# A change to a kernel

A Trainium2 kernel in raw Bass. Each change is traced through the code before it is run; then its result is given, and at the end why.

## The inputs

From the reference program:

~~~python
D_MODEL = 2048
BATCH = 1
SEQ = 256
DEPTH = 1
DEC_BATCH = 8
DEC_SEQ = 1
PAST_LEN = 2048
PAGE_SIZE = 128
MIX_WIDTH = D_MODEL
RW_WIDTH = MIX_WIDTH // 2
RW_HEAD = 64
RW_HEADS = RW_WIDTH // RW_HEAD
RW_LORA_W = 64
RW_LORA_A = 64
RW_LORA_G = 160
RW_COLS = 3 * RW_WIDTH + RW_LORA_W + RW_LORA_A + RW_LORA_G
RW_SPLITS = (RW_WIDTH, 2 * RW_WIDTH, 3 * RW_WIDTH, 3 * RW_WIDTH + RW_LORA_W, 3 * RW_WIDTH + RW_LORA_W + RW_LORA_A)
RW_LNX_EPS = 64e-5
NSA_WIDTH = MIX_WIDTH - RW_WIDTH
NSA_DK = 64
NSA_HEADS = NSA_WIDTH // NSA_DK
NSA_KV_HEADS = 4
NSA_GROUP = NSA_HEADS // NSA_KV_HEADS
NSA_KV = NSA_KV_HEADS * NSA_DK
CMP_STRIDE = 16
CMP_BLOCK = 2 * CMP_STRIDE
CMP_HID = 128
SLC_BLOCK = 64
SLC_RATIO = SLC_BLOCK // CMP_STRIDE
N_SEL = 16
WINDOW = 512
NSA_QBLK = 64
NSA_SPLITS = tuple(NSA_WIDTH + i * NSA_KV for i in range(7))
NSA_COLS = NSA_WIDTH + 6 * NSA_KV + 3 * NSA_HEADS
IN_COLS = RW_COLS + NSA_COLS
MEM_TOKENS = 256
X_HEADS = 4
X_HEAD_DIM = 128
~~~

The reference program's inputs, by name, type and shape:

~~~text
x_prompt: float32 [1, 256, 2048]
x_sample: float32 [8, 1, 2048]
mem_prompt: float32 [1, 256, 2048]
state_rwkv_shift: float32 [8, 3360]
state_rwkv_wkv: float32 [8, 16, 64, 64]
cache_cmp_k: float32 [160, 128, 4, 64]
cache_cmp_v: float32 [160, 128, 4, 64]
cache_slc_k: float32 [160, 128, 4, 64]
cache_slc_v: float32 [160, 128, 4, 64]
cache_win_k: float32 [8, 512, 4, 64]
cache_win_v: float32 [8, 512, 4, 64]
cache_mem_k: float32 [8, 256, 4, 128]
cache_mem_v: float32 [8, 256, 4, 128]
page_table: int32 [8, 16]
norm_mix_g: float32 [2048]
w_in: float32 [2048, 5968]
rw_mu: float32 [3360]
rw_w0: float32 [1024]
rw_w2: float32 [64, 1024]
rw_a0: float32 [1024]
rw_a2: float32 [64, 1024]
rw_g2: float32 [160, 1024]
rw_k_k: float32 [1024]
rw_k_a: float32 [1024]
rw_r_k: float32 [16, 64]
rw_lnx_g: float32 [1024]
rw_lnx_b: float32 [1024]
cmp_w1: float32 [2, 32, 64, 128]
cmp_b1: float32 [2, 128]
cmp_w2: float32 [2, 128, 64]
nsa_norm_g: float32 [1024]
w_out: float32 [2048, 2048]
norm_x_g: float32 [2048]
mem_norm_g: float32 [2048]
xq: float32 [2048, 512]
xk: float32 [2048, 512]
xv: float32 [2048, 512]
xo: float32 [512, 2048]
norm_ffn_g: float32 [2048]
peer_wq: float32 [2048, 2048]
peer_sub_keys: float32 [8, 2, 128, 128]
peer_u: float32 [16384, 2048]
peer_v: float32 [16384, 2048]
norm_f_g: float32 [2048]
~~~

## The kernel

This version passes the check below. Parts that the changes do not touch are left out, as marked.

~~~python
from contextlib import ExitStack
import numpy as np
import concourse.bass as bass
from concourse import mybir
ALU = mybir.AluOpType
ACT = mybir.ActivationFunctionType
AX = mybir.AxisListType.X
F32 = mybir.dt.float32
U32 = mybir.dt.uint32
I32 = mybir.dt.int32
BF16 = mybir.dt.bfloat16
ds = bass.DynSlice
P = 128
D = 2048
KC = D // P
TP, TS = 256, 8
T = TP + TS
RWC = 27
C_R, C_K, C_V, C_WA, C_G = 0, 8, 16, 24, 25
C_Q, C_KC, C_VC, C_KS, C_VS, C_KW, C_VW, C_GL = 27, 35, 37, 39, 41, 43, 45, 47
NCH = 48
CH = 32
NB = TP // CH
NCB = TP // 16 - 1
N_PHYS = 160
PG = 16
NCS = 127
NBLK = 33
RING = 4
# ... lines 30 to 50 left out
    def put(name, v, rows=P):
# ... lines 52 to 81 left out
        def sb(st, name, shape, dt=F32):
            names[0] += 1
            return st.enter_context(nc.sbuf_tensor(f"{name}_{names[0]}", shape, dt))
        def sem(name):
            names[0] += 1
            return top.enter_context(nc.semaphore(f"{name}_{names[0]}"))
        ps = top.enter_context(nc.psum_tensor("ps", [P, 8, 512], F32))
        con = sb(top, "con", [P, NCON])
        vec = sb(top, "vec", [P, NVEC])
        def cst(name, rows=P):
            a, n = CON[name]
            return con[0:rows, a:a + n]
# ... lines 94 to 96 left out
        ident, ones, bones = cst("ident"), cst("ones"), cst("bones")
        dve_step, act_step, pool_step = sem("dve_step"), sem("act_step"), sem("pool_step")
        steps = {"dve": 0, "act": 0, "pool": 0}
        def link(eng, ins):
            steps["dve"] += 1
            ins.then_inc(dve_step, 1)
            eng.wait_ge(dve_step, steps["dve"])
# ... lines 104 to 222 left out
        g.sb = sb
        g.sem = sem
        g.ps = ps
        g.cst = cst
        g.vcol = vcol
        g.ident = ident
        g.ones = ones
        g.bones = bones
        g.link = link
# ... lines 232 to 253 left out
                uT = sb(s3, "uT", [P, NCH, T])
# ... lines 255 to 270 left out
            wv = sb(st, "wv", [P, KC, 512])
# ... lines 272 to 294 left out
    nc, d, ps = g.nc, g.d, g.ps
# ... lines 296 to 324 left out
    nc, ps = g.nc, g.ps
# ... lines 326 to 339 left out
def rwkv(g, uT, cat):
    nc, d, ps, sb, sem, link, alink = g.nc, g.d, g.ps, g.sb, g.sem, g.link, g.alink
    ident, vcol, cst = g.ident, g.vcol, g.cst
    g.loads([(d["o_shift"], uT[:, 0:RWC, TP - 1:T])])
    with ExitStack() as st:
# ... lines 345 to 349 left out
        with ExitStack() as s1:
# ... lines 351 to 358 left out
            with nc.Block() as block:
# ... lines 360 to 379 left out
                def _(act):
# ... lines 381 to 384 left out
                    for m in range(8):
# ... lines 386 to 388 left out
                        act.activation(gg[:, m, :], ps[:, 3 * (m % 2) + 2, 0:T], ACT.Copy).then_inc(s_sig, 1)
# ... lines 390 to 460 left out
def rwkv_prompt(g, uT, kp, b_, sg, tmp, rt, y):
    nc, d, ps, sb, sem, link, alink = g.nc, g.d, g.ps, g.sb, g.sem, g.link, g.alink
    ident, cst = g.ident, g.cst
    r, kk, v = uT[:, 0:8, 0:TP], uT[:, 8:16, 0:TP], uT[:, 16:24, :]
    bt, kt = b_[:, :, 0:TP], kp[:, :, 0:TP]
    with ExitStack() as st:
        pc = sb(st, "pc", [P, NB, 8])
        state = sb(st, "state", [P, NB + 1, 8, 64])
# ... lines 469 to 471 left out
        with nc.Block() as block:
            @block.vector
            def _(dve):
# ... lines 475 to 484 left out
                dve.tensor_tensor(kt, e, kt, ALU.mult).then_inc(s_x, 1)
# ... lines 486 to 489 left out
            def _(act):
                act.wait_ge(s_cum, 1)
                act.activation(e, cum, ACT.Exp, scale=DECAY).then_inc(s_e, 1)
                act.wait_ge(s_x, 1)
                act.activation(e, cum, ACT.Exp, scale=-DECAY).then_inc(s_e, 1)
                act.wait_ge(s_x, 2)
                act.activation(e, t2, ACT.Exp, scale=DECAY).then_inc(s_e, 1)
# ... lines 497 to 499 left out
        with nc.Block() as block:
# ... lines 501 to 512 left out
            def _(dve):
                for m in range(8):
                    dve.wait_ge(s_mm, m + 1)
                    dve.tensor_tensor(y[:, m, 0:TP], ps[:, m % 4, 0:TP], y[:, m, 0:TP], ALU.add).then_inc(s_used, 1)
        g.loads([(d["o_pwkv"], state[:, NB, :, :])])
def rwkv_tile(g, tile, uT, bt, kt, v, pc, state, qT, y, spare):
    nc, ps, sb, sem, link = g.nc, g.ps, g.sb, g.sem, g.link
    ident, cst = g.ident, g.cst
    tok = slice(tile * P, (tile + 1) * P)
    tri = cst("tri")
    with ExitStack() as st:
        rows4 = sb(st, "rows4", [P, 4, 8, P])
        w = sb(st, "w", [P, 16, P])
        at = sb(st, "at", [P, 4, 8, 64])
        s_tr, s_cp = sem("rows_turned"), sem("rows_copied")
        with nc.Block() as block:
            @block.tensor
            def _(pe):
                for m in range(8):
                    if m >= 4:
                        pe.wait_ge(s_cp, m - 3)
                    for n, src in enumerate((uT[:, 8 + m, tok], bt[:, m, tok], kt[:, m, tok], v[:, m, tok])):
                        mm = pe.transpose(ps[:, m % 4, n * P:(n + 1) * P], src, ident)
                    mm.then_inc(s_tr, 1)
            @block.vector
            def _(dve):
                for m in range(8):
                    dve.wait_ge(s_tr, m + 1)
                    dve.tensor_copy(rows4[:, :, m, :], ps[:, m % 4, :].rearrange("p (n c) -> p n c", n=4)
                                    ).then_inc(s_cp, 1)
# ... lines 543 to 555 left out
        with nc.Block() as block:
            @block.tensor
            def _(pe):
                def step(n, grp, B, b0):
                    heads = heads_of(grp)
                    if n == 0:
                        for i, (m, h) in enumerate(heads):
                            rows = slice(64 * h, 64 * h + 64)
                            arm = uT[rows, m:m + 9:8, tok]
                            half = slice(256 * (i % 2), 256 * (i % 2) + 256)
# ... lines 566 to 603 left out
                    else:
                        for i, (m, h) in enumerate(heads):
                            rows = slice(64 * h, 64 * h + 64)
                            for c in range(4):
                                tk = slice(CH * c, CH * c + CH)
# ... lines 609 to 621 left out
            def _(dve):
                def answer(n, grp, B, b0, count):
                    def wide(x):
                        return x.rearrange("p i t -> p (i t)")
                    if n == 0:
                        strict = tri[:, 0:P].unsqueeze(1).broadcast_to([P, 2, P])
                        incl = tri[:, P:2 * P].unsqueeze(1).broadcast_to([P, 2, P])
                        for i2 in range(2):
# ... lines 630 to 635 left out
                            last = dve.tensor_tensor(B["rk"][:, 0, two, :], bankk[:, :, 0, :], incl, ALU.mult)
                    elif n == 1:
# ... lines 638 to 641 left out
                        last = dve.tensor_copy(wide(B["nv"][:, 0, :, :]), ps[:, b0 + 1, 0:256])
                    elif n < 10:
                        q = (n - 2) // 2
                        a, b = q % 2, (q + 1) % 2
                        if n % 2 == 0:
                            if q < 3:
                                dve.tensor_copy(wide(B["xs"][:, b, :, :]), ps[:, b0 + 1, :])
                            last = dve.tensor_copy(wide(B["ms"][:, b, :, :]), ps[:, b0, :])
                        else:
                            dve.wait_ge(s_v, count - 1)
                            last = dve.tensor_tensor(wide(B["rs"][:, b, :, :]), ps[:, b0 + 2, :],
                                                     wide(B["rs"][:, a, :, :]), ALU.add)
                    elif n == 10:
                        last = dve.tensor_copy(wide(w[:, 4 * grp:4 * grp + 4, :]), ps[:, b0 + 3, :])
                    elif n == 11:
                        m2 = slice(2 * grp, 2 * grp + 2)
                        dve.tensor_tensor(qT[:, m2, tok], ps[:, b0, 0:256].rearrange("p (m t) -> p m t", m=2),
                                          uT[:, m2, tok], ALU.add)
                        last = dve.tensor_copy(y[:, m2, tok], ps[:, b0 + 1, 0:256].rearrange("p (m t) -> p m t", m=2))
                    else:
                        m2 = slice(2 * grp, 2 * grp + 2)
                        for h in range(2):
                            rows = slice(64 * h, 64 * h + 64)
                            eye = ident[rows, rows].unsqueeze(1).broadcast_to([64, 2, 64])
                            for c in range(4):
                                last = dve.tensor_tensor(at[rows, c, m2, :], ps[rows, b0 + c, 0:P].rearrange(
                                    "p (m j) -> p m j", m=2), eye, ALU.add)
                    last.then_inc(s_v, 1)
                count = 0
                for two in range(2):
                    for n in range(STEPS):
                        for k in range(2):
                            dve.wait_ge(s_pe, count + 1)
                            answer(n, 2 * two + k, bufs[k], 4 * k, count)
                            count += 1
        s_st, s_ev = sem("state_mm"), sem("state_new")
# ... lines 678 to 705 stand in the diff
    ident = g.ident
    with ExitStack() as st:
        S = sb(st, "S", [P, 64, 64])
        big = sb(st, "big", [P, 64, 64])
        vs = sb(st, "vs", [P, 6, 64])
        packed = sb(st, "packed", [P, 6, TS, 8])
        sa = sb(st, "sa", [P, 64])
        yr = sb(st, "yr", [P, 64])
        s_in, s_pk, s_tr, s_cp, s_y, s_yt, s_out = (sem(n) for n in (
            "st_in", "packed", "turned", "rows", "y_rows", "y_turned", "st_out"))
        with nc.Block() as block:
            @block.sync
            def _(sp):
                sp.dma_start(S[:, :, :].rearrange("p i j -> p (i j)"), d["wkv"]).then_inc(s_in, 16)
                sp.wait_ge(s_y, 1)
                sp.dma_start(d["o_swkv"], S[:, :, :].rearrange("p i j -> p (i j)")).then_inc(s_out, 16)
                sp.wait_ge(s_out, 16)
            @block.tensor
            def _(pe):
# ... lines 725 to 731 left out
                mm.then_inc(s_tr, 1)
# ... lines 733 to 738 left out
            def _(dve):
# ... lines 740 to 743 left out
                dve.wait_ge(s_tr, 1)
                dve.tensor_copy(vs[:, :, :].rearrange("p n c -> p (n c)"), ps[:, 0, 0:384]).then_inc(s_cp, 1)
                dve.wait_ge(s_cp, 2)
# ... lines 747 to 759 left out
                dve.tensor_reduce(yr[:, :], big[:, :, :], AX, ALU.add).then_inc(s_y, 1)
# ... lines 761 to 764 left out
            def _(act):
                act.wait_ge(s_cp, 1)
                act.activation(vs[:, 5, :], vs[:, 5, :], ACT.Exp, scale=DECAY).then_inc(s_cp, 1)
def nsa_prompt(g, uT, cat):
    nc, d, ps, sb, sem, link = g.nc, g.d, g.ps, g.sb, g.sem, g.link
    ident, cst, vcol = g.ident, g.cst, g.vcol
    with ExitStack() as st:
        vnat = sb(st, "vnat", [P, 2, 2, 256])
        gates = sb(st, "gates", [P, 2, 48])
        kcb = sb(st, "kcb", [P, 2, NCB])
        vcb = sb(st, "vcb", [NCB, 4, 64])
        with ExitStack() as s1:
# ... lines 777 to 779 left out
            s_in, s_sg, s_mm, s_cp, s_h = (sem(n) for n in ("np_in", "np_gates", "np_mm", "np_copied", "np_hid"))
            with nc.Block() as block:
# ... lines 782 to 819 left out
                def _(act):
                    act.activation(uT[0:48, C_GL, :], uT[0:48, C_GL, :], ACT.Sigmoid).then_inc(s_sg, 1)
                    for kv in range(2):
                        act.wait_ge(s_mm, 4 + kv)
                        for h in range(2):
                            act.activation(hid[:, kv, h, :, :],
                                           ps[:, 3 + 2 * kv + h, 0:2 * NCB].rearrange("p (a c) -> p a c", a=2),
                                           ACT.Gelu_apprx_tanh, bias=vcol("b1", kv)).then_inc(s_h, 1)
                @block.vector
                def _(dve):
                    for n in range(2):
                        dve.wait_ge(s_mm, n + 1)
                        dve.tensor_copy(vnat[:, n, :, :].rearrange("p t c -> p (t c)"), ps[:, n, :])
                    dve.wait_ge(s_mm, 3)
                    dve.tensor_copy(gates[:, :, :].rearrange("p t c -> p (t c)"), ps[:, 2, 0:96])
                    dve.wait_ge(s_mm, 6)
# ... lines 836 to 843 stand in the diff
        s_pad, s_sc, s_m, s_nm, s_ex, s_p, s_tr, s_pt, s_pv, s_o = (sem(n) for n in (
            "padded", "scores", "masked", "maxima", "exps", "weights", "turned", "turned_copied", "products", "taken"))
        with nc.Block() as block:
            @block.tensor
            def _(pe):
# ... lines 849 to 867 stand in the diff
                    pair = u // 2
                    if h == 0 and pair >= 2:
                        pe.wait_ge(s_o, pair - 1)
                    kc = (2 * p + h) * 64
# ... lines 872 to 884 stand in the diff
                pv(N - 1)
            @block.vector
# ... lines 887 to 911 stand in the diff
                    dst = gates_p[:, t, :].rearrange("p (h n) -> p h n", n=3)
                    dve.tensor_copy(dst[:, :, 0:2], src[:, :, 1:3])
                    dve.tensor_scalar(dst[:, :, 2], src[:, :, 0], cst("cvalid")[:, t:t + 1], None, ALU.mult)
                link(dve, dve.memset(S[:, :, 2, :], NEG))
                for u in range(N + 1):
                    if u < N:
                        first(u)
                    if u >= 1:
                        second(u - 1)
# ... lines 921 to 937 stand in the diff
                    act.activation(cat[:, 8 + 4 * p + gq, t * P:(t + 1) * P], ps[:, 6 + pair % 2, 0:P],
                                   ACT.Copy).then_inc(s_o, 1)
                for u in range(N + 2):
                    if u < N:
                        exps(u)
                    if 1 <= u <= N:
                        copy(u - 1)
                    if u >= 3 and u % 2 == 1:
                        take((u - 3) // 2)
def nsa_sample(g, uT, cat):
    nc, d, ps, sb, sem, link, alink = g.nc, g.d, g.ps, g.sb, g.sem, g.link, g.alink
    ident, ones, cst, vcol = g.ident, g.ones, g.cst, g.vcol
    PW = 2 * P
    with ExitStack() as st:
        free = uT[:, 0:RWC, :].rearrange("p c t -> p (c t)")
        Q = free[:, 0:16 * P]
        vcb = sb(st, "vcb", [P, 8, 256])
# ... lines 955 to 986 left out
        with ExitStack() as s1:
# ... lines 988 to 998 left out
            with nc.Block() as block:
                @block.sync
                def _(sp):
                    sp.dma_start(w1[:, :, :, :], d["cmp_w1"]).then_inc(s_in, 16)
                    sp.dma_start(w2[:, :, :], d["cmp_w2"]).then_inc(s_in, 16)
                    for b in range(TS):
                        if b >= 2:
                            sp.wait_ge(s_done, b - 1)
                        with sp.Fori(0, PG) as j:
                            page = sp.value_load(ptab[0:1, ds(j + b * PG, 1)], min_val=0, max_val=N_PHYS - 1)
# ... lines 1009 to 1012 left out
                def _(pe):
                    pe.wait_ge(s_in, 32)
                    for b in range(TS):
                        pe.wait_ge(s_pg[b % 2], 16 * PG * (b // 2 + 1))
# ... lines 1017 to 1054 left out
                def _(act):
                    for m in range(2 * TS):
                        act.wait_ge(s_lh, 2 * m + 1)
                        act.activation(lo[:, :], ps[:, 5, :], ACT.Copy).then_inc(s_lo, 1)
                        act.wait_ge(s_hs, m + 1)
                        act.activation(hid[:, :, :], hs[:, :, :], ACT.Gelu_apprx_tanh, bias=vcol("b1", m % 2)
                                       ).then_inc(s_hid, 1)
                @block.vector
                def _(dve):
                    for m in range(2 * TS):
                        dve.wait_ge(s_lh, 2 * m + 2)
                        dve.wait_ge(s_lo, m + 1)
                        dve.tensor_tensor(hs[:, :, :], ps[:, 6, :].rearrange("p (k c) -> p k c", k=4)[:, :, 1:P],
                                          lo[:, :].rearrange("p (k c) -> p k c", k=4)[:, :, 0:NCS], ALU.add
                                          ).then_inc(s_hs, 1)
                        dve.wait_ge(s_cb, m + 1)
                        if m % 2 == 0:
                            if m >= 2:
                                dve.wait_ge(s_c, m // 2)
                            dve.tensor_copy(kcb[:, :, :], ps[:, 7, 0:256].rearrange("p (a c) -> p a c", a=2)[:, :, 0:NCS]
                                            ).then_inc(s_cbc, 1)
                        else:
# ... lines 1077 to 1088 stand in the diff
            with nc.Block() as block:
# ... lines 1090 to 1101 stand in the diff
                    dve.tensor_copy(wk[:, :, :, 0], uT[:, C_KW:C_KW + 2, TP:T].rearrange("p a b -> p b a")
                                    ).then_inc(s_new, 1)
                @block.tensor
                def _(pe):
                    pe.wait_ge(s_new, 1)
                    for b in range(TS):
                        for p in range(2):
                            pe.matmul(ps[:, 5, :], q_of(p, b), wk[:, b, p, :],
                                      start=(b == 0 and p == 0), stop=(b == TS - 1 and p == 1))
                            pe.matmul(ps[:, 6, 0:1], q_of(p, b), uT[:, C_KS + p, TP + b:TP + b + 1],
                                      start=(b == 0 and p == 0), stop=(b == TS - 1 and p == 1))
        A_W, A_C, A_N, A_E = 2048, 2560, 2560 + NCS, 2560 + P
        W = sb(st, "W", [P, A_E])
        pT = sb(st, "pT", [P, 21, P])
        nm, sm, gr = (sb(st, n, [P, 3]) for n in ("nm", "sm", "gr"))
        with ExitStack() as s1:
            imp = sb(s1, "imp", [32, 4 * NBLK + 4])
            ims = sb(s1, "ims", [32, NBLK])
            wk2 = sb(s1, "wk2", [32, NBLK])
# ... lines 1121 to 1123 left out
            with nc.Block() as block:
                @block.vector
                def _(dve):
                    link(dve, dve.tensor_copy(W[:, A_C:A_C + NCS], ps[:, 4, 0:NCS]))
                    link(dve, dve.tensor_reduce(nm[:, 0:1], W[:, A_C:A_C + NCS], AX, ALU.max))
                    dve.tensor_scalar(nm[:, 0:1], nm[:, 0:1], -0.125, None, ALU.mult).then_inc(s_v, 1)
# ... lines 1130 to 1159 left out
                    dve.tensor_scalar(nm[:, 1:3], nm[:, 1:3], -0.125, None, ALU.mult).then_inc(s_v, 1)
# ... lines 1161 to 1169 left out
                def _(act):
                    act.wait_ge(s_v, 1)
                    act.activation(W[:, A_C:A_N], W[:, A_C:A_N], ACT.Exp, scale=0.125, bias=nm[:, 0:1],
                                   accum_out=sm[:, 0:1]).then_inc(s_a, 1)
                    act.wait_ge(s_v, 4)
                    act.activation(W[:, 0:A_W], W[:, 0:A_W], ACT.Exp, scale=0.125, bias=nm[:, 1:2],
                                   accum_out=sm[:, 1:2])
                    act.activation(W[:, A_N:A_E], W[:, A_N:A_E], ACT.Exp, scale=0.125, bias=nm[:, 1:2])
                    act.activation(W[:, A_W:A_C], W[:, A_W:A_C], ACT.Exp, scale=0.125, bias=nm[:, 2:3],
                                   accum_out=sm[:, 2:3]).then_inc(s_a, 1)
                @block.tensor
                def _(pe):
                    pe.wait_ge(s_v, 2)
                    pe.matmul(ps[0:32, 7, 0:NCS], cst("gsum"), W[:, A_C:A_N], start=True, stop=True).then_inc(s_p, 1)
                    pe.wait_ge(s_v, 3)
                    pe.matmul(ps[:, 7, P:P + NBLK], cst("gexp", 32), wk2[:, :], start=True, stop=True).then_inc(s_p, 1)
        with ExitStack() as s1:
            wv = sb(s1, "wv", [P, TS, 4, PW])
            diag = sb(s1, "diag", [P, 2, P])
# ... lines 1189 to 1194 stand in the diff
                @block.sync
# ... lines 1196 to 1209 stand in the diff
                    for n in range(2):
                        pe.matmul(ps[:, 6, n * P:(n + 1) * P], ones, diag[:, n, :], start=True, stop=True)
                    for n in range(21):
                        if n % 4 == 0 and n >= 8:
                            pe.wait_ge(s_cp, n // 4 - 1)
                        w = P if n < 20 else NCS
                        mm = pe.transpose(ps[0:w, (n // 4) % 2, (n % 4) * P:(n % 4 + 1) * P], W[:, n * P:n * P + w], ident)
                        if n % 4 == 3 or n == 20:
# ... lines 1218 to 1236 stand in the diff
                    link(dve, dve.tensor_scalar(diag[:, 1, :], ident, W[:, A_W:A_W + 1], None, ALU.mult))
                    dve.memset(W[:, A_W:A_W + 1], 0.0).then_inc(s_d, 1)
                    for n in range(6):
# ... lines 1240 to 1256 stand in the diff
                            src = o[rows, 64 * p:64 * p + 64].rearrange("q (b k e) -> q k e b", b=8, k=2)[:, h]
                            dve.tensor_copy(cat[rows, 8 + 4 * p:12 + 4 * p, TP:T], src)
def cross(g, memk, memv, xT, ring):
    nc, d, ps, sb, sem, link = g.nc, g.d, g.ps, g.sb, g.sem, g.link
    ident, cst = g.ident, g.cst
    SC = float(P) ** -0.5
    with ExitStack() as st:
        qx = sb(st, "qx", [P, 4, T])
        ox = sb(st, "ox", [P, 4, T])
        wo = sb(st, "wo", [P, 4, D])
        ck = sb(st, "ck", [P, TS, 4, TP])
        cv = sb(st, "cv", [P, TS, 2, 512])
# ... lines 1269 to 1279 left out
        S = sb(st, "S", [P, 9, TP])
        pT = sb(st, "pT", [P, 9, 2, P])
        mx, nm, sm, rs = (sb(st, n, [P, 9]) for n in ("mx", "nm", "sm", "rs"))
        s_q, s_sc, s_nm, s_ex, s_p, s_tr, s_cp, s_pv, s_o = (sem(n) for n in (
            "x_q", "x_scores", "x_max", "x_exp", "x_weights", "x_turned", "x_copied", "x_products", "x_taken"))
        with nc.Block() as block:
            @block.tensor
            def _(pe):
# ... lines 1288 to 1297 left out
                for u in range(9):
                    r = P if u < 8 else 32
                    pe.wait_ge(s_p, u + 1)
                    if u >= 2:
                        pe.wait_ge(s_cp, u - 1)
                    for m in range(2):
                        mm = pe.transpose(ps[:, 5 + u % 2, m * P:m * P + r], S[0:r, u, m * P:(m + 1) * P], ident[0:r, 0:r])
                    mm.then_inc(s_tr, 1)
                for u in range(8):
                    h = u // 2
                    pe.wait_ge(s_cp, u + 1)
                    if u >= 4:
                        pe.wait_ge(s_o, u - 3)
# ... lines 1311 to 1313 left out
                    mm.then_inc(s_pv, 1)
                pe.wait_ge(s_cp, 9)
# ... lines 1316 to 1320 left out
                mm.then_inc(s_pv, 1)
            @block.vector
            def _(dve):
# ... lines 1324 to 1326 left out
                for u in range(9):
# ... lines 1328 to 1331 left out
                    dve.tensor_scalar(nm[0:r, u:u + 1], mx[0:r, u:u + 1], -SC, None, ALU.mult).then_inc(s_nm, 1)
                for u in range(9):
# ... lines 1334 to 1336 left out
                    dve.tensor_scalar(S[0:r, u, :], S[0:r, u, :], rs[0:r, u:u + 1], None, ALU.mult).then_inc(s_p, 1)
                for u in range(9):
                    r = P if u < 8 else 32
                    dve.wait_ge(s_tr, u + 1)
                    dve.tensor_copy(pT[:, u, :, 0:r], ps[:, 5 + u % 2, 0:TP].rearrange("p (m t) -> p m t", m=2)[:, :, 0:r]
                                    ).then_inc(s_cp, 1)
                for u in range(8):
                    dve.wait_ge(s_pv, u + 1)
                    dve.tensor_copy(ox[:, u // 2, (u % 2) * P:(u % 2 + 1) * P], ps[:, u % 4, 0:P]).then_inc(s_o, 1)
                dve.wait_ge(s_pv, 9)
# ... lines 1347 to 1349 left out
            def _(act):
                for u in range(9):
                    r = P if u < 8 else 32
                    act.wait_ge(s_nm, min(2 * (u // 2) + 2, 9))
                    act.activation(S[0:r, u, :], ps[0:r, u // 2, (u % 2) * TP:(u % 2 + 1) * TP], ACT.Exp, scale=SC,
                                   bias=nm[0:r, u:u + 1], accum_out=sm[0:r, u:u + 1]).then_inc(s_ex, 1)
        s_mm, s_add = sem("xo_products"), sem("xo_added")
        with nc.Block() as block:
# ... lines 1358 to 1367 left out
            def _(dve):
                for m in range(KC):
                    dve.wait_ge(s_mm, m + 1)
                    dve.tensor_tensor(xT[:, m, :], ps[:, m % 4, 0:T], xT[:, m, :], ALU.add).then_inc(s_add, 1)
def peer(g, xT, ring):
    nc, d, ps, sb, sem, link = g.nc, g.d, g.ps, g.sb, g.sem, g.link
    s_keys, s_res = g.sem("keys_in"), g.sem("residual_out")
    with ExitStack() as st:
        jT, gT = (sb(st, n, [P, T]) for n in ("jT", "gT"))
        rows = sb(st, "rows", [P, T], U32)
        chosen_i = sb(st, "chosen_i", [P, 3, P], BF16)
        H = sb(st, "H", [P, 2, T, P // 2])
# ... lines 1380 to 1394 left out
def activate(g, hf, H, q, keys, spare, s_keys, jT, gT, rows, chosen_i, ring):
    nc, d, ps, sb, sem, link = g.nc, g.d, g.ps, g.sb, g.sem, g.link
    ident, cst = g.ident, g.cst
    landed, used, drained = g.landed, g.used, g.drained
    r0, N = g.rounds[0], P // RING
    g.rounds[0] += N
    LOW = -3e38
    PER = 4
    assert 3 * PER * RING <= P // 2
    with ExitStack() as st:
# ... lines 1405 to 1420 left out
        s_mm, s_cp, s_v, s_e, s_r, s_tr, s_ct = (sem(n) for n in (
            "key_scores", "scores_copied", "shifted", "exps", "choices", "choices_turned", "choices_copied"))
        parts = [(0, P), (P, P), (TP, TS)]
        with nc.Block() as block:
# ... lines 1425 to 1433 left out
            def _(pe):
# ... lines 1435 to 1444 left out
                for t, (a, n) in enumerate(parts):
# ... lines 1446 to 1455 left out
                    mm.then_inc(s_tr, 1)
                rounds(3 * PER, N)
            @block.scalar
            def _(act):
                def rounds(a, b, half=0):
                    with act.Fori(a, b) as i:
                        for k in range(RING):
                            act.wait_ge(used[k], i + (r0 + 1))
                            to = H[:, half, :, ds(i * RING + (k - half * (P // 2)), 1)].rearrange("p t j -> p (t j)")
                            act.activation(to, ps[:, k, 0:T], ACT.Gelu_apprx_tanh).then_inc(drained[k], 1)
                for t, (a, n) in enumerate(parts):
# ... lines 1467 to 1469 left out
                    for c in range(4):
                        ins = act.activation(s[0:n, 4 * c:4 * c + 4, :].rearrange("p a k -> p (a k)"), ps[0:n, 4 + c, :],
                                             ACT.Copy)
                    ins.then_inc(s_cp, 1)
                    rounds(PER * t, PER * t + PER - 1)
                    act.wait_ge(s_v, t + 1)
                    act.activation(res[0:n, 2, :], res[0:n, 2, :], ACT.Exp).then_inc(s_e, 1)
# ... lines 1477 to 1481 left out
            def _(dve):
                def top16(n, x, y, vals, idx, count):
                    for c in range(count):
                        last = dve.max(vals[0:n, c, 0:8], x[0:n, c, :])
                    link(dve, last)
                    for c in range(count):
                        dve.max_index(idx[0:n, c, 0:8], vals[0:n, c, 0:8], x[0:n, c, :])
                        last = dve.match_replace(y[0:n, c, :], vals[0:n, c, 0:8], x[0:n, c, :], LOW)
                    link(dve, last)
                    for c in range(count):
                        last = dve.max(vals[0:n, c, 8:16], y[0:n, c, :])
                    link(dve, last)
                    for c in range(count):
                        last = dve.max_index(idx[0:n, c, 8:16], vals[0:n, c, 8:16], y[0:n, c, :])
                    link(dve, last)
                for t, (a, n) in enumerate(parts):
                    dve.wait_ge(s_cp, t + 1)
# ... lines 1499 to 1506 left out
                    dve.tensor_tensor(res[0:n, 2, :].rearrange("p (h k) -> p h k", k=16), cv[0:n, :, :],
                                      cv[0:n, :, 0:1].broadcast_to([n, 8, 16]), ALU.subtract).then_inc(s_v, 1)
# ... lines 1509 to 1524 left out
                    dve.tensor_tensor(ex, ex, z[0:n, :].unsqueeze(2).broadcast_to([n, 8, 16]), ALU.mult).then_inc(s_r, 1)
                    dve.wait_ge(s_tr, t + 1)
# ... lines 1527 to 1538 left out
def combine(g, jT, gT, rows, chosen_i, H, xT, ring):
    nc, d, ps, sb, sem, link = g.nc, g.d, g.ps, g.sb, g.sem, g.link
    cst = g.cst
# ... lines 1542 to 1546 left out
    F = [low[:, KC * T:KC * T + D], high[:, 0:D], high[:, D:2 * D]]
# ... lines 1548 to 1555 left out
    N = len(groups)
# ... lines 1557 to 1706 left out
    wide = np.zeros((D, NCH * P), w.dtype)
# ... lines 1708 to 1770 left out
~~~

## The check

Each version is built for the chip and then run in the instruction-level simulator with its race detector on. The run must end, and the outputs must be finite and agree with the reference within bounds. A version can fail by a data race, a semaphore race, a deadlock, NaN or inf, wrong values, a read of memory that it has not written, or a refusal by the build. The simulator fills memory that was never written with NaN and refuses most reads of bytes that still belong to an earlier tile. The race detector takes semaphore waits and drains, with what follows from them, as order. Queue order serves between TensorE's matmuls and transposes, except in the row-tile case below; on another engine it does not order a compute instruction's write after an earlier compute instruction's read, whatever the distance. It also counts as data races, when nothing orders them, two engines on one PSUM bank and 32-partition quadrant, reads included; two matmuls from different row tiles of one tiling mode into one bank and quadrant; and two Pool instructions in which different Q7 cores both read or both write the same 16 partitions, the cores being counted from each operand's start partition. A wait on an engine's compute instruction covers its earlier compute instructions. Most reads of SBUF or PSUM bytes last written under another tensor's name are refused, padding included.

## Change 1, to the kernel above

~~~diff
--- before.py
+++ after.py
@@ -678,28 +678,35 @@
         with nc.Block() as block:
             @block.tensor
             def _(pe):
+                for m in range(8):
+                    for h in range(2):
+                        rows = slice(64 * h, 64 * h + 64)
+                        for c in range(4):
+                            tk = slice(CH * c, CH * c + CH)
+                            pe.matmul(ps[rows, c, m * 64:m * 64 + 64], rows4[tk, 1, m, 64 * h:64 * h + 64],
+                                      w[tk, 4 * (m // 2) + 2 * h + m % 2, 64:P], start=(m == 0), stop=False,
+                                      tile_position=(CH * c, 64 * h), skip_group_check=True)
+                        for c in range(4):
+                            tk = slice(CH * c, CH * c + CH)
+                            pe.matmul(ps[rows, c, m * 64:m * 64 + 64], rows4[tk, 2, m, 64 * h:64 * h + 64],
+                                      rows4[tk, 3, m, 64 * h:64 * h + 64], start=False, stop=False,
+                                      tile_position=(CH * c, 64 * h), skip_group_check=True)
                 for c in range(4):
-                    tk = slice(CH * c, CH * c + CH)
                     if c >= 1:
                         pe.wait_ge(s_ev, c)
                     for m in range(8):
                         for h in range(2):
                             rows = slice(64 * h, 64 * h + 64)
-                            out = ps[rows, c % 2, m * 64:m * 64 + 64]
-                            pos = (CH * c, 64 * h)
-                            pe.matmul(out, rows4[tk, 1, m, 64 * h:64 * h + 64], w[tk, 4 * (m // 2) + 2 * h + m % 2, 64:P],
-                                      start=True, stop=False, tile_position=pos)
-                            pe.matmul(out, rows4[tk, 2, m, 64 * h:64 * h + 64], rows4[tk, 3, m, 64 * h:64 * h + 64],
-                                      start=False, stop=False, tile_position=pos)
-                            mm = pe.matmul(out, at[rows, c, m, :], state[rows, 4 * tile + c, m, :],
-                                           start=False, stop=True)
+                            mm = pe.matmul(ps[rows, c, m * 64:m * 64 + 64], at[rows, c, m, :],
+                                           state[rows, 4 * tile + c, m, :], start=False, stop=(m == 7),
+                                           skip_group_check=True)
                     mm.then_inc(s_st, 1)
             @block.vector
             def _(dve):
                 for c in range(4):
                     dve.wait_ge(s_st, c + 1)
                     n = 4 * tile + c
-                    dve.tensor_tensor(state[:, n + 1, :, :], ps[:, c % 2, :].rearrange("p (m j) -> p m j", m=8),
+                    dve.tensor_tensor(state[:, n + 1, :, :], ps[:, c, :].rearrange("p (m j) -> p m j", m=8),
                                       pc[:, n, :].unsqueeze(2).broadcast_to([P, 8, 64]), ALU.mult).then_inc(s_ev, 1)
 def rwkv_sample(g, r, v, kk, kp, b_, sg, y):
     nc, d, ps, sb, sem, link = g.nc, g.d, g.ps, g.sb, g.sem, g.link
@@ -836,8 +843,8 @@
                     dve.tensor_copy(kcb[:, :, :].rearrange("p a c -> p (a c)"), ps[:, 7, 0:2 * NCB])
                     dve.tensor_copy(vcb[:, :, :].rearrange("p a c -> p (a c)"), ps[0:NCB, 7, 64:320])
         gates_p = sb(st, "gates_p", [P, 2, 48])
-        S = sb(st, "S", [P, 2, 3, TP])
-        mx, nm, sm, gr = (sb(st, n, [P, 2, 3]) for n in ("mx", "nm", "sm", "gr"))
+        S = sb(st, "S", [P, 3, 3, TP])
+        mx, nm, sm, gr = (sb(st, n, [P, 3, 3]) for n in ("mx", "nm", "sm", "gr"))
         pT = sb(st, "pT", [P, 2, 5, P])
         units = [(p, gq, t, h) for p in range(2) for gq in range(4) for t in range(2) for h in range(2)]
         N = len(units)
@@ -849,19 +856,23 @@
                 def scores(u):
                     p, gq, t, h = units[u]
                     rows = slice(64 * h, 64 * h + 64)
+                    w = (t + 1) * P
                     q = uT[rows, C_Q + 4 * p + gq, t * P:(t + 1) * P]
                     if u >= 2:
                         pe.wait_ge(s_m, u - 1)
-                    pe.matmul(ps[:, h, 0:TP], q, uT[rows, C_KS + p, 0:TP], start=True, stop=True)
-                    pe.matmul(ps[:, h, TP:2 * TP], q, uT[rows, C_KW + p, 0:TP], start=True, stop=True)
+                    pe.matmul(ps[:, h, 0:w], q, uT[rows, C_KS + p, 0:w], start=True, stop=True)
+                    pe.matmul(ps[:, h, TP:TP + w], q, uT[rows, C_KW + p, 0:w], start=True, stop=True)
                     pe.matmul(ps[:, 2 + h, 0:NCB], q, kcb[rows, p, :], start=True, stop=True).then_inc(s_sc, 1)
                 def turn(u):
+                    t = units[u][2]
                     pe.wait_ge(s_p, u + 1)
                     if u >= 1:
                         pe.wait_ge(s_pt, u)
-                    for n in range(4):
-                        pe.transpose(ps[:, 4, n * P:(n + 1) * P], S[:, u % 2, n // 2, (n % 2) * P:(n % 2 + 1) * P], ident)
-                    pe.transpose(ps[0:NCB, 5, 0:P], S[:, u % 2, 2, 0:NCB], ident).then_inc(s_tr, 1)
+                    for n in range(2):
+                        for kt in range(t + 1):
+                            k = n * (t + 1) + kt
+                            pe.transpose(ps[:, 4, k * P:(k + 1) * P], S[:, u % 3, n, kt * P:(kt + 1) * P], ident)
+                    pe.transpose(ps[0:NCB, 5, 0:P], S[:, u % 3, 2, 0:NCB], ident).then_inc(s_tr, 1)
                 def pv(u):
                     p, gq, t, h = units[u]
                     pe.wait_ge(s_pt, u + 1)
@@ -872,13 +883,14 @@
                     out = ps[64 * h:64 * h + 64, 6 + pair % 2, 0:P]
                     for n in range(2):
                         for kt in range(t + 1):
-                            pe.matmul(out, vnat[:, n, kt, kc:kc + 64], pT[:, u % 2, 2 * n + kt, :],
+                            pe.matmul(out, vnat[:, n, kt, kc:kc + 64], pT[:, u % 2, n * (t + 1) + kt, :],
                                       start=(n == 0 and kt == 0), stop=False)
                     pe.matmul(out, vcb[:, 2 * p + h, :], pT[0:NCB, u % 2, 4, :], start=False, stop=True).then_inc(s_pv, 1)
                 scores(0)
+                scores(1)
                 for u in range(N):
-                    if u + 1 < N:
-                        scores(u + 1)
+                    if u + 2 < N:
+                        scores(u + 2)
                     turn(u)
                     if u >= 1:
                         pv(u - 1)
@@ -887,25 +899,28 @@
             def _(dve):
                 def first(u):
                     p, gq, t, h = units[u]
+                    w = (t + 1) * P
                     dve.wait_ge(s_sc, u + 1)
-                    if u >= 2:
-                        dve.wait_ge(s_tr, u - 1)
-                    mask = cst("causal")[:, t * TP:(t + 1) * TP].unsqueeze(1).broadcast_to([P, 2, TP])
-                    dve.tensor_tensor(S[:, u % 2, 0:2, :], ps[:, h, :].rearrange("p (a k) -> p a k", a=2), mask, ALU.add)
-                    dve.tensor_tensor(S[:, u % 2, 2, 0:NCB], ps[:, 2 + h, 0:NCB],
+                    if u >= 3:
+                        dve.wait_ge(s_tr, u - 2)
+                    mask = cst("causal")[:, t * TP:t * TP + w].unsqueeze(1).broadcast_to([P, 2, w])
+                    dve.tensor_tensor(S[:, u % 3, 0:2, 0:w], ps[:, h, :].rearrange("p (a k) -> p a k", a=2)[:, :, 0:w], mask,
+                                      ALU.add)
+                    dve.tensor_tensor(S[:, u % 3, 2, 0:NCB], ps[:, 2 + h, 0:NCB],
                                       cst("cmask")[:, t * NCB:(t + 1) * NCB], ALU.add).then_inc(s_m, 1)
                     dve.wait_ge(s_m, u + 1)
-                    link(dve, dve.tensor_reduce(mx[:, u % 2, :], S[:, u % 2, :, :], AX, ALU.max))
-                    dve.tensor_scalar(nm[:, u % 2, :], mx[:, u % 2, :], -0.125, None, ALU.mult).then_inc(s_nm, 1)
+                    link(dve, dve.tensor_reduce(mx[:, u % 3, :], S[:, u % 3, :, 0:w], AX, ALU.max))
+                    dve.tensor_scalar(nm[:, u % 3, :], mx[:, u % 3, :], -0.125, None, ALU.mult).then_inc(s_nm, 1)
                 def second(u):
                     p, gq, t, h = units[u]
+                    w = (t + 1) * P
                     a = ((2 * p + h) * 4 + gq) * 3
                     dve.wait_ge(s_ex, u + 1)
-                    link(dve, dve.reciprocal(gr[:, u % 2, :], sm[:, u % 2, :]))
-                    link(dve, dve.tensor_tensor(gr[:, u % 2, :], gr[:, u % 2, :], gates_p[:, t, a:a + 3], ALU.mult))
-                    dve.tensor_scalar(S[:, u % 2, 2, 0:NCB], S[:, u % 2, 2, 0:NCB], gr[:, u % 2, 2:3], None, ALU.mult)
-                    dve.tensor_tensor(S[:, u % 2, 0:2, :], S[:, u % 2, 0:2, :],
-                                      gr[:, u % 2, 0:2].unsqueeze(2).broadcast_to([P, 2, TP]), ALU.mult
+                    link(dve, dve.reciprocal(gr[:, u % 3, :], sm[:, u % 3, :]))
+                    link(dve, dve.tensor_tensor(gr[:, u % 3, :], gr[:, u % 3, :], gates_p[:, t, a:a + 3], ALU.mult))
+                    dve.tensor_scalar(S[:, u % 3, 2, 0:NCB], S[:, u % 3, 2, 0:NCB], gr[:, u % 3, 2:3], None, ALU.mult)
+                    dve.tensor_tensor(S[:, u % 3, 0:2, 0:w], S[:, u % 3, 0:2, 0:w],
+                                      gr[:, u % 3, 0:2].unsqueeze(2).broadcast_to([P, 2, w]), ALU.mult
                                       ).then_inc(s_p, 1)
                 for t in range(2):
                     src = gates[:, t, :].rearrange("p (h n) -> p h n", n=3)
@@ -921,17 +936,20 @@
             @block.scalar
             def _(act):
                 def exps(u):
+                    w = (units[u][2] + 1) * P
                     act.wait_ge(s_nm, u + 1)
-                    for n, w in enumerate((TP, TP, NCB)):
-                        ins = act.activation(S[:, u % 2, n, 0:w], S[:, u % 2, n, 0:w], ACT.Exp, scale=0.125,
-                                             bias=nm[:, u % 2, n:n + 1], accum_out=sm[:, u % 2, n:n + 1])
+                    for n, k in enumerate((w, w, NCB)):
+                        ins = act.activation(S[:, u % 3, n, 0:k], S[:, u % 3, n, 0:k], ACT.Exp, scale=0.125,
+                                             bias=nm[:, u % 3, n:n + 1], accum_out=sm[:, u % 3, n:n + 1])
                     ins.then_inc(s_ex, 1)
                 def copy(u):
+                    k = 2 * (units[u][2] + 1)
                     act.wait_ge(s_tr, u + 1)
                     if u >= 2:
                         act.wait_ge(s_pv, u - 1)
-                    act.activation(pT[:, u % 2, 0:4, :].rearrange("p n t -> p (n t)"), ps[:, 4, :], ACT.Copy)
-                    act.activation(pT[0:NCB, u % 2, 4, :], ps[0:NCB, 5, 0:P], ACT.Copy).then_inc(s_pt, 1)
+                    act.activation(pT[:, u % 2, 0:k, :].rearrange("p n t -> p (n t)"), ps[:, 4, 0:k * P], ACT.Copy)
+                    act.activation(pT[0:NCB, u % 2, 4, :], ps[0:NCB, 5, 0:P], ACT.Copy
+                                   ).then_inc(s_pt, 1)
                 def take(pair):
                     p, gq, t, _ = units[2 * pair]
                     act.wait_ge(s_pv, 2 * pair + 2)
@@ -1077,12 +1095,12 @@
                             dve.tensor_copy(vcb[0:NCS, m // 2, :], ps[0:NCS, 7, 256:512]).then_inc(s_cbc, 1)
         VS = 4
         vpages = sb(st, "vpages", [P, VS, PG, PW])
-        s_vp = [sem(f"vpages{k}") for k in range(VS)]
-        def value_pages(eng, b):
-            with eng.Fori(0, PG) as j:
+        s_vp = [[sem(f"vpages{k}_{m}") for m in range(4)] for k in range(VS)]
+        def value_pages(eng, b, m):
+            with eng.Fori(4 * m, 4 * m + 4) as j:
                 page = eng.value_load(ptab[0:1, ds(j + b * PG, 1)], min_val=0, max_val=N_PHYS - 1)
                 eng.dma_start(vpages[:, b % VS, ds(j, 1), :],
-                              d["slc_v"][ds(page, 1), :, :].rearrange("a p n -> p a n")).then_inc(s_vp[b % VS], 16)
+                              d["slc_v"][ds(page, 1), :, :].rearrange("a p n -> p a n")).then_inc(s_vp[b % VS][m], 16)
         with ExitStack() as s1:
             wk = sb(s1, "wk", [P, TS, 2, 512])
             s_in, s_new, s_w = sem("window_in"), sem("window_new"), sem("window_scores")
@@ -1090,12 +1108,14 @@
                 @block.sync
                 def _(sp):
                     sp.dma_start(wk[:, :, :, :], d["win_k"]).then_inc(s_in, 16)
-                    value_pages(sp, 0)
-                    value_pages(sp, 2)
+                    for m in range(4):
+                        value_pages(sp, 0, m)
+                        value_pages(sp, 2, m)
                 @block.scalar
                 def _(act):
-                    value_pages(act, 1)
-                    value_pages(act, 3)
+                    for m in range(4):
+                        value_pages(act, 1, m)
+                        value_pages(act, 3, m)
                 @block.vector
                 def _(dve):
                     dve.wait_ge(s_in, 16)
@@ -1189,6 +1209,7 @@
             o = sb(s1, "o", [P, P])
             t = sb(s1, "t", [P, P])
             t2 = sb(s1, "t2", [P, P])
+            wide = sb(s1, "wide", [P, 512])
             s_in, s_d, s_tr, s_cp, s_pv, s_o, s_z = (sem(n) for n in (
                 "wv_in", "diag_made", "w_turned", "w_copied", "pv_done", "o_copied", "zeroed"))
             with nc.Block() as block:
@@ -1196,14 +1217,16 @@
                 def _(sp):
                     sp.dma_start(wv[:, :, :, :], d["win_v"]).then_inc(s_in, 16)
                     sp.wait_ge(g.stored, g.n_stored[0])
-                    for b in range(VS, TS, 2):
-                        sp.wait_ge(s_pv, b - VS + 1)
-                        value_pages(sp, b)
+                    for m in range(4):
+                        sp.wait_ge(s_pv, m + 1)
+                        value_pages(sp, VS, m)
+                        value_pages(sp, VS + 2, m)
                 @block.scalar
                 def _(act):
-                    for b in range(VS + 1, TS, 2):
-                        act.wait_ge(s_pv, b - VS + 1)
-                        value_pages(act, b)
+                    for m in range(4):
+                        act.wait_ge(s_pv, m + 1)
+                        value_pages(act, VS + 1, m)
+                        value_pages(act, VS + 3, m)
                 @block.tensor
                 def _(pe):
                     pe.wait_ge(s_d, 1)
@@ -1218,19 +1241,30 @@
                             mm.then_inc(s_tr, 1)
                     pe.wait_ge(s_cp, 6)
                     pe.wait_ge(s_in, 16)
-                    for b in range(TS):
-                        pe.wait_ge(s_vp[b % VS], 16 * PG * (b // VS + 1))
-                        for p in range(2):
-                            cols = slice(p * 64 + b * 8, p * 64 + b * 8 + 8)
-                            pc = slice(p * P, (p + 1) * P)
-                            for n in range(16):
-                                pe.matmul(ps[:, 7, cols], vpages[:, b % VS, n, pc], pT[:, n, cols],
-                                          start=(n == 0), stop=False)
-                            for n in range(4):
-                                pe.matmul(ps[:, 7, cols], wv[:, b, n, pc], pT[:, 16 + n, cols], start=False, stop=False)
-                            mm = pe.matmul(ps[:, 7, cols], vcb[0:NCS, b, pc], pT[0:NCS, 20, cols],
-                                           start=False, stop=True)
-                        mm.then_inc(s_pv, 1)
+                    def cols(half, bb):
+                        a = 32 * (2 * half + bb // 2)
+                        return slice(a, a + 32)
+                    for half in range(2):
+                        def product(bb, w, x, start=False, stop=False):
+                            return pe.matmul(ps[32 * bb:32 * bb + 32, 7, half * PW:(half + 1) * PW], w, x, start=start,
+                                             stop=stop, tile_position=(0, 32 * bb))
+                        for n in range(16):
+                            for bb in range(4):
+                                if n % 4 == 0:
+                                    pe.wait_ge(s_vp[bb][n // 4], 64 * (half + 1))
+                                mm = product(bb, pT[:, n, cols(half, bb)], vpages[:, bb, n, :], start=(n == 0))
+                            if n % 4 == 3:
+                                mm.then_inc(s_pv, 1)
+                        for n in range(4):
+                            for bb in range(4):
+                                product(bb, pT[:, 16 + n, cols(half, bb)], wv[:, 4 * half + bb, n, :])
+                        for bb in range(4):
+                            mm = product(bb, pT[0:NCS, 20, cols(half, bb)], vcb[0:NCS, 4 * half + bb, :], stop=True)
+                    mm.then_inc(s_pv, 1)
+                    pe.wait_ge(s_o, 1)
+                    for n in range(4):
+                        mm = pe.transpose(ps[:, 5, n * P:(n + 1) * P], wide[:, n * P:(n + 1) * P], ident)
+                    mm.then_inc(s_z, 1)
                 @block.vector
                 def _(dve):
                     dve.tensor_scalar(diag[:, 0, :], ident, W[:, A_N:A_E], None, ALU.mult)
@@ -1240,17 +1274,27 @@
                         dve.wait_ge(s_tr, n + 1)
                         k = 4 if n < 5 else 1
                         w = P if n < 5 else NCS
-                        dve.tensor_copy(pT[0:w, 4 * n:4 * n + k, :].rearrange("p n t -> p (n t)"), ps[0:w, n % 2, 0:k * P]
-                                        ).then_inc(s_cp, 1)
+                        to = pT[0:w, 4 * n:4 * n + k, :].rearrange("q n (c p r) -> q n p c r", p=2, r=16)
+                        of = ps[0:w, n % 2, 0:k * P].rearrange("q (n p c r) -> q n p c r", p=2, c=4, r=16)
+                        dve.tensor_copy(to, of).then_inc(s_cp, 1)
                     for n, (c0, dst) in enumerate(((C_VS, t), (C_VW, t2))):
                         new = uT[:, c0:c0 + 2, TP:T]
                         dve.tensor_tensor(dst[:, :].rearrange("p (a b r) -> p a b r", a=2, b=8),
                                           ps[:, 6, n * P:(n + 1) * P].rearrange("p (a b r) -> p a b r", a=2, b=8),
                                           new.unsqueeze(3).broadcast_to([P, 2, 8, 8]), ALU.mult)
                     link(dve, dve.memset(o[:, 0:1], 0.0))
-                    dve.wait_ge(s_pv, TS)
                     link(dve, dve.tensor_tensor(t[:, :], t[:, :], t2[:, :], ALU.add))
-                    link(dve, dve.tensor_tensor(o[:, :], ps[:, 7, 0:P], t[:, :], ALU.add))
+                    dve.wait_ge(s_pv, 9)
+                    dve.tensor_copy(wide[:, :], ps[:, 7, :]).then_inc(s_o, 1)
+                    dve.wait_ge(s_z, 1)
+                    back = ps[:, 5, :].rearrange("q (h p f r) -> q h p f r", h=2, p=2, f=2)
+                    sums = [x[:, :].rearrange("q (p h f c e) -> q p h f c e", p=2, h=2, f=2, c=2) for x in (o, t)]
+                    for p in range(2):
+                        for c in range(2):
+                            a = 40 * c + 16 * p
+                            last = dve.tensor_tensor(sums[0][:, p, :, :, c, :], back[:, :, p, :, a:a + 8],
+                                                     sums[1][:, p, :, :, c, :], ALU.add)
+                    link(dve, last)
                     for p in range(2):
                         for h in range(2):
                             rows = slice(64 * h, 64 * h + 64)
~~~

### Trace

1. Hunks in order.
   - State update: banks `c` replace `c % 2`; the two 32-row products move ahead of the chain, with `start=(m == 0)`.
   - `nsa_prompt`: `S`, `mx`, `nm`, `sm`, `gr` go to three slots; widths become `w=(t+1)*P`; `pT` is indexed `n*(t+1)+kt`; scores run two units ahead.
   - `nsa_sample`: 16 semaphores `s_vp[k][m]`, value pages in batches of four; `wide` [P,512]; a permuted `pT`; products on column tiles of bank 7; transposes into bank 5; `s_pv` reaches 9; `s_o` and `s_z` are used.

2. State update, row tiles. Does one bank and quadrant receive two row tiles of one mode? Bank `c` gets its 32-row tiles only from row `CH * c`. Later `at[rows, c, m, :]` uses row 64h and writes quadrants 2h and 2h+1, so h=0 and h=1 do not meet. The 32-row and 64-row products are of different tiling modes, which the race rule does not pair.

3. Written-bits. For c=0, h=0, m=0 the start clears bank 0 on quadrants 0 and 1; m=1..7 find clear bits at columns 64m and overwrite; the `rows4` product adds, then the `at` product adds. h=1 clears only quadrants 2 and 3. The Trainium skill's PSUM page gives this as a working idiom: first flag once per bank and quadrant, later groups on disjoint columns. No later start occurs, so all 512 columns hold three-term sums.

4. Handshake there. `pe.wait_ge(s_ev, c)` precedes the read of `state[..., 4*tile+c]`, written by the vector engine at c-1. The vector engine reads bank c after `s_st` c+1 while PE can only be on bank c+1. `s_st` ends at 4. Banks 2 and 3 were last used in the preceding Block, as banks 0 and 1 were.

5. `nsa_prompt`, deadlock? PE: sc0, sc1, sc2 (`s_m`≥1), turn0 (`s_p`≥1), sc3 (`s_m`≥2), turn1 (`s_p`≥2, `s_pt`≥1), pv0. Vector: first0, first1, second0, first2, second1, first3 (`s_tr`≥1), second2. Scalar: exps0, exps1, copy0, exps2, copy1, exps3, copy2, take0. first2 needs sc2, which needs only first0; first3 needs turn0, which needs second0, already issued. take0 needs pv1, issued after turn2, which needs copy1. In the middle, pv4 follows turn5 and needs take0, already due. At the end u=31 issues no scores and `pv(N - 1)` closes. Order is consistent.

6. Slot reuse. Does first(3) overwrite S slot 0 too early? `dve.wait_ge(s_tr, u - 2)` gives `s_tr`≥1, so turn0 has read it, and through `s_p` second0 is complete. `nm` slot 0 was read by exps0, covered by second0's `s_ex`. The `mx` read precedes `s_nm`, which precedes `s_ex`. The `gr` readers precede `s_p`, then turn0. Scalar's `sm` write in exps3 follows `s_nm` 4, which follows second0's reciprocal. Score banks alternate by h, and sc(u) waits for first(u-2).

7. Widths. For t=0, w=128: scores fill 0:128 and 256:384 of bank h, and the masked add reads exactly those. Row 2 of the reduce, 0:128, is `NCB`=15 fresh columns plus NEG from `memset(S[:, :, 2, :], NEG)` on all three slots. Dropped keys 128..255 are in the future for t=0. turn writes blocks k=0,1; copy takes `0:k*P`=256 columns; pv reads 0 and 1. For t=1 the blocks are 0..3. `pT` slot reuse rests on `s_pv` u-1, i.e. pv(u-2).

8. Value pages. Can a batch be overwritten or miscounted? Each `s_vp[bb][m]` gets four DMAs of 16, so 64, and 128 after the second round. `sp.wait_ge(s_pv, m + 1)` is met at half 0, n=4m+3, bb=3, after PE has waited 64 on all four bb and read pages 4m..4m+3. Only then do requests for b=4..7 go out, to slots 0..3. No increment of the second round overlaps the first wait. Half 1 waits 128, and those DMAs need only half 0, so no cycle exists. `s_pv`: 4 + 4 + 1 = 9, the last increment standing outside the half loop.

9. Product layout. The `pT` copy sends source column 64p+16c+r to 32c+16p+r. `cols(half, bb)` selects c=2*half+bb//2, which holds b=4*half+bb at r=8*(bb%2)+e. Stationary [128,32], moving [128,256], output rows 32bb..32bb+31: legal, and K=127 stays in row tile 0. Each quadrant starts at n=0 and stops on `vcb`; half 1's start clears bits only, and half 0's data stays.

   Four groups are open in bank 7 at once without `skip_group_check`. They lie in four quadrants, which the Trainium skill calls independent. Whether the simulator's group check is coarser is not visible in the printed lines.

10. Read-back. `wide` is fully written: 4 quadrants by 2 halves of 256 columns. PE waits `s_o` 1, transposes into bank 5, and bumps `s_z`. Column there is 256half+128p+row, with row 64f+32c+16p+8c+e, so a=40c+16p matches `a = 40 * c + 16 * p`. The destination, 64p+32h+16f+8c+e, equals 64p+8b+e with b=4half+2f+c. The crossed blocks (query p against the other value half) are skipped. Bank 5's window scores were consumed in an earlier Block.

11. Vector operands. The four adds have one PSUM and one SBUF input and three free dims. The `pT` copy has four free dims, within the 4-D layout. `t` is linked before use; the `o` memset is linked before the overwrites; `link(dve, last)` covers all four adds before `o` is read. The copy out of bank 7 waits for 9, after PE's last write there.

12. Space. `S` grows 3072 bytes and `wide` adds 2048; residents such as ptab are left out, so the total cannot be formed. Twelve more semaphores against the 256 on the core, of which some are reserved: the full count is not printed.

13. Weighing. No race, cycle, unwritten read or index error was found. The riskiest new access is the interleaved column-tile accumulation in bank 7, closed by the output rows `32 * bb:32 * bb + 32`, which give each group its own quadrant, and by `dve.wait_ge(s_pv, 9)`. What remains is space and checks on unseen lines. The forecast is a pass.

Verdict before the run: it passes the check (chance of passing: 77 in 100).

### Result

The version passed the check. It also gave the right result on a Trainium2 chip.

## Why change 1 passed

A near version failed with a data race:

~~~text
PsumBankConflict: PSUM bank conflict (core 0): PE WRITE(ps) and the earlier DVE READ(ps) both use PSUM bank 2, partitions 0-31, and nothing orders them: the earlier instruction is DVE instruction #579 and engine PE is only synchronized with DVE instructions through #577.
Prior Instruction I-3963 : DVE TensorTensor out=[dt.float32@S_116_set+2048:[[2304, 128], [1, 15]]] in=[dt.float32@ps_set+1024:[[4096, 128], [1, 15]], dt.float32@con_1_set+1423:[[2139, 128], [1, 15]]] op=AluOpType.add  update:S[masked_124]++1
[cut]
~~~

From that version to this one:

~~~diff
--- before.py
+++ after.py
@@ -867,11 +867,11 @@
                     t = units[u][2]
                     pe.wait_ge(s_p, u + 1)
-                    if u >= 2:
-                        pe.wait_ge(s_pt, u - 1)
+                    if u >= 1:
+                        pe.wait_ge(s_pt, u)
                     for n in range(2):
                         for kt in range(t + 1):
                             k = n * (t + 1) + kt
-                            pe.transpose(ps[:, 4 + u % 2, k * P:(k + 1) * P], S[:, u % 3, n, kt * P:(kt + 1) * P], ident)
-                    pe.transpose(ps[0:NCB, 2 + u % 2, P:2 * P], S[:, u % 3, 2, 0:NCB], ident).then_inc(s_tr, 1)
+                            pe.transpose(ps[:, 4, k * P:(k + 1) * P], S[:, u % 3, n, kt * P:(kt + 1) * P], ident)
+                    pe.transpose(ps[0:NCB, 5, 0:P], S[:, u % 3, 2, 0:NCB], ident).then_inc(s_tr, 1)
                 def pv(u):
                     p, gq, t, h = units[u]
@@ -948,6 +948,6 @@
                     if u >= 2:
                         act.wait_ge(s_pv, u - 1)
-                    act.activation(pT[:, u % 2, 0:k, :].rearrange("p n t -> p (n t)"), ps[:, 4 + u % 2, 0:k * P], ACT.Copy)
-                    act.activation(pT[0:NCB, u % 2, 4, :], ps[0:NCB, 2 + u % 2, P:2 * P], ACT.Copy
+                    act.activation(pT[:, u % 2, 0:k, :].rearrange("p n t -> p (n t)"), ps[:, 4, 0:k * P], ACT.Copy)
+                    act.activation(pT[0:NCB, u % 2, 4, :], ps[0:NCB, 5, 0:P], ACT.Copy
                                    ).then_inc(s_pt, 1)
                 def take(pair):
~~~

The easiest place to break was the transposes of `turn(u)`, now issued after `scores(u + 2)`. They must land in banks that no unordered vector or scalar access shares. Here they go to banks 4 and 5: `pe.transpose(ps[0:NCB, 5, 0:P], S[:, u % 3, 2, 0:NCB], ident)`, read only by scalar's `copy`. `pe.wait_ge(s_pt, u)` orders turn(u) after copy(u-1), the last reader.

The near version put the small transpose into `ps[0:NCB, 2 + u % 2, P:2 * P]`, a bank that also holds the compressed scores, `ps[:, 2 + h, 0:NCB]`. The message shows that add reading bank 2 (15 columns at element 1024 of the printed pattern, where bank 2 begins at 512 fp32 values a bank) against a PE write there, with PE synchronized only through #577 and the read being #579. The PE instruction is cut off; likely it is turn(u) meeting first(u+2), which has the same parity. turn(u) waits `s_p` u+1, which covers second(u), but the vector engine issues first(u+2) after second(u), so no wait of turn(u) covers it. In the printed version PE touches banks 2 and 3 only in `scores(u)`, behind `pe.wait_ge(s_m, u - 1)`, the increment on that add.

The rule (two engines, one bank and quadrant) is on the skill's PSUM page and in the message.

The trace in hindsight. The forecast was right. Step 6 decided it, briefly: "sc(u) waits for first(u-2)" covers the score banks. Step 5 quotes turn1's `s_pt`≥1, but no step says outright that banks 4 and 5 are apart from the score banks, the place where the near version broke.

The recounted waits and numbers agree.

Steps 9 and 12 left the group check, space and semaphore total to unseen lines; the pass settles these, and the chip run gave the right result.

To carry over. When PE work is moved ahead by a unit, list for each PSUM bank and quadrant every other engine's access and the wait that orders it; a transpose parked in spare columns of a score bank needs a wait on that bank's vector reader too.
